# A change to a kernel

A Trainium2 kernel in raw Bass. Each change is traced through the code before it is run; then its result is given, and at the end why.

## The inputs

From the reference program:

~~~python
D_MODEL = 1024
BATCH = 1
SEQ = 256
DEPTH = 2
D_FF = 2816
HEAD_DIM_A = 64
N_HEADS_A = 8
N_KV_HEADS_A = 2
GROUP_A = N_HEADS_A // N_KV_HEADS_A
WINDOW = 128
BLOCK = 128
N_HEADS_B = 8
Q_LORA_RANK = 256
KV_LORA_RANK = 128
QK_NOPE_DIM = 64
QK_ROPE_DIM = 32
QK_DIM_B = QK_NOPE_DIM + QK_ROPE_DIM
V_DIM_B = 64
ROPE_BASE = 10000.0
WIDTH_A = N_HEADS_A * HEAD_DIM_A
WIDTH_B = N_HEADS_B * V_DIM_B
IN_SPLITS = (WIDTH_A, N_KV_HEADS_A * HEAD_DIM_A, N_KV_HEADS_A * HEAD_DIM_A,
             Q_LORA_RANK, KV_LORA_RANK, QK_ROPE_DIM, D_MODEL, D_MODEL)
IN_WIDTH = sum(IN_SPLITS)
IN_OFFSETS = tuple(int(o) for o in np.cumsum(IN_SPLITS)[:-1])
EPS = 1e-6
NEG = -1e30
kernel_name = "hybrid_swa_sink_mla_gated_macaron"
_drawn_inputs = setup_inputs
def setup_inputs(seed: int = 0) -> dict:
    key = jax.random.key(seed)
    ks = iter(jax.random.split(key, 32))
    L = DEPTH
    def w(shape, fan_in):
        return jax.random.normal(next(ks), shape, jnp.float32) * fan_in ** -0.5
    def gain(shape):
        return 1.0 + 0.02 * jax.random.normal(next(ks), shape, jnp.float32)
    x = jax.random.normal(next(ks), (BATCH, SEQ, D_MODEL), jnp.float32)
    start = jax.random.randint(next(ks), (BATCH, 1), 0, 4096, dtype=jnp.int32)
    positions = start + jnp.arange(SEQ, dtype=jnp.int32)[None, :]
    return {
        "x": x,
        "positions": positions,
        "ffn1_norm": gain((L, D_MODEL)),
        "ffn1_w_gate": w((L, D_MODEL, D_FF), D_MODEL),
        "ffn1_w_up": w((L, D_MODEL, D_FF), D_MODEL),
        "ffn1_w_down": w((L, D_FF, D_MODEL), D_FF),
        "mix_norm": gain((L, D_MODEL)),
        "w_in": w((L, D_MODEL, IN_WIDTH), D_MODEL),
        "swa_q_norm": gain((L, HEAD_DIM_A)),
        "swa_k_norm": gain((L, HEAD_DIM_A)),
        "swa_sinks": 0.5 * jax.random.normal(next(ks), (L, N_HEADS_A), jnp.float32),
        "mla_q_lora_norm": gain((L, Q_LORA_RANK)),
        "mla_w_uq": w((L, Q_LORA_RANK, N_HEADS_B * QK_DIM_B), Q_LORA_RANK),
        "mla_kv_lora_norm": gain((L, KV_LORA_RANK)),
        "mla_w_ukv": w((L, KV_LORA_RANK, N_HEADS_B * (QK_NOPE_DIM + V_DIM_B)), KV_LORA_RANK),
        "mla_q_norm": gain((L, QK_DIM_B)),
        "mla_k_norm": gain((L, QK_DIM_B)),
        "w_branch_a": w((L, WIDTH_A, D_MODEL), WIDTH_A),
        "w_branch_b": w((L, WIDTH_B, D_MODEL), WIDTH_B),
        "w_out": w((L, D_MODEL, D_MODEL), D_MODEL),
        "ffn2_norm": gain((L, D_MODEL)),
        "ffn2_w_gate": w((L, D_MODEL, D_FF), D_MODEL),
        "ffn2_w_up": w((L, D_MODEL, D_FF), D_MODEL),
        "ffn2_w_down": w((L, D_FF, D_MODEL), D_FF),
    }
def setup_inputs(seed=0):
    import zlib
    import numpy as np
    out = dict(_drawn_inputs(seed))
    spreads = {}
    factors = {'ffn1_norm': 4.458,
     'mix_norm': 6.258,
     'swa_q_norm': 8.0,
     'swa_k_norm': 8.0,
     'swa_sinks': 22.968,
     'mla_q_lora_norm': 8.0,
     'mla_kv_lora_norm': 8.0,
     'mla_q_norm': 8.0,
     'mla_k_norm': 8.0,
     'ffn2_norm': 5.159}
    for name, (base, spread) in spreads.items():
        noise = np.random.default_rng([zlib.crc32(name.encode()), seed]).standard_normal(out[name].shape)
        drawn = base * np.exp(spread * noise) if base else spread * noise
        out[name] = __import__('jax').numpy.asarray(drawn.astype(out[name].dtype))
    for name, factor in factors.items():
        out[name] = (out[name] * factor).astype(out[name].dtype)
    return out
~~~

## The kernel

This version passes the check below. Parts that the changes do not touch are left out, as marked.

~~~python
from contextlib import ExitStack
import numpy as np
import concourse.bass as bass
from concourse import mybir
F32 = mybir.dt.float32
F32R = mybir.dt.float32r
I32 = mybir.dt.int32
ALU = mybir.AluOpType
ACT = mybir.ActivationFunctionType
AX = mybir.AxisListType.X
P = 128
D_MODEL, SEQ, DEPTH, D_FF = 1024, 256, 2, 2816
TT = SEQ // P
KC = D_MODEL // P
HALF = 512
HA, DA, GA = 8, 64, 4
HB, NOPE, ROPE, VB = 8, 64, 32, 64
QKB = NOPE + ROPE
QRANK, KVRANK = 256, 128
EPS = 1e-6
NEG = -1e30
SCALE_A = DA ** -0.5
SCALE_B = float(np.float32(QKB ** -0.5))
FB = D_FF // P
GU_COLS = 2 * KC * P
DN_COLS = D_MODEL
PROJ_COLS = 512 + 128 + 128 + QRANK + KVRANK + ROPE
Q0, K0, V0, CQ0, CKV0, KR0 = 0, 512, 640, 768, 1024, 1152
UQ_COLS = QRANK // P * HB * QKB
UKV_COLS = HB * (NOPE + VB)
MIX = ([("proj", k) for k in range(KC)] + [("gate", j) for j in range(4)] + [("uq", 0), ("ukv", 0)]
       + [("gate", j) for j in range(4, KC)] + [("branch", j) for j in range(4)] + [("out", j) for j in range(4)])
UQ, UKV, GATE4, BRANCH, OUT = KC + 4, KC + 5, KC + 6, KC + 10, KC + 14
MIX_SLOTS = 3
MIX_COLS = {"proj": PROJ_COLS, "gate": GU_COLS, "uq": UQ_COLS, "ukv": UKV_COLS, "branch": GU_COLS, "out": GU_COLS}
MIX0 = FB
FFN2_0 = FB + len(MIX)
BLOCKS = 2 * FB + len(MIX)
def at_block(kind, j):
    return MIX0 + MIX.index((kind, j))
assert FB % 2 == 0 and BLOCKS % 2 == 0 and FFN2_0 % 2 == 0
GATE_BANK = (1, 2, 1, 2, 3, 2, 3, 2)
LATENT_BANK = (4, 5, 6, 7, 0, 1, 3, 2)
ROOT_STEPS = 9
RSQRT_SEED = float(0x5f3759df)
TWO_PI = 2 * np.pi
TWO_PI_PARTS = (6.28125, float(np.float32(TWO_PI - 6.28125) // 2 ** -20 * 2 ** -20), 0.0)
TWO_PI_PARTS = TWO_PI_PARTS[:2] + (float(np.float32(TWO_PI - TWO_PI_PARTS[0] - TWO_PI_PARTS[1])),)
HALF_PI = float(np.float32(np.pi / 2))
PI_IN = 3.1415925
ROUND = 1.5 * 2.0 ** 23
TAB_STEPS = 7 + 2 * 11
V_STEPS = 29
SEGS = 3
class Signal:
    def __init__(self, sem, per_layer, first=0):
        self.sem, self.per_layer, self.first = sem, per_layer, first
    def at(self, layer, k):
        return layer * self.per_layer + (k + 1 + self.first)
def build(nc, x_in, pos_in, cols_in, rows_in, w_ffn, w_proj, w_gate, w_uq, w_ukv, w_branch, w_out,
          masks_in, freq_in, out):
    with ExitStack() as ctx:
        def sb(name, shape, dt=F32):
            return ctx.enter_context(nc.sbuf_tensor(name, shape, dt))
        def signal(name, per_layer, first=0):
            return Signal(ctx.enter_context(nc.semaphore(name)), per_layer, first)
        w_raw = sb("w_raw", [P, MIX_SLOTS * GU_COLS])
        w_hi = sb("w_hi", [P, MIX_SLOTS * GU_COLS], F32R)
        w_lo = sb("w_lo", [P, MIX_SLOTS * GU_COLS], F32R)
        raw = [w_raw[:, i * (GU_COLS + DN_COLS):(i + 1) * (GU_COLS + DN_COLS)] for i in range(2)]
        wh_gu, wl_gu = ([w[:, i * GU_COLS:(i + 1) * GU_COLS] for i in range(2)] for w in (w_hi, w_lo))
        wh_d, wl_d = ([w[:, 2 * GU_COLS + i * DN_COLS:2 * GU_COLS + (i + 1) * DN_COLS] for i in range(2)]
                      for w in (w_hi, w_lo))
# ... lines 74 to 93 left out
        PT = qkB_PT[:, :].rearrange("p (h n) -> p h n", h=HB)
        qTB = sb("qTB", [QKB, HB, SEQ])
        kTB = sb("kTB", [QKB, HB, SEQ])
        S = sb("S", [P, HB, SEGS * P])
        O = sq[:, 0:TT * HB * VB].rearrange("p (t n) -> p t n", t=TT)
        oTh = sb("oTh", [P, 8, SEQ], F32R)
        oTl = sb("oTl", [P, 8, SEQ], F32R)
        SG = sb("SG", [P, KC, 2 * SEQ])
# ... lines 102 to 132 left out
        ps = ctx.enter_context(nc.psum_tensor("ps", [P, 8, HALF], F32))
# ... lines 134 to 187 left out
        b_ps = signal("b_ps", 8)
        bq_T = signal("bq_T", 4)
        bk_T = signal("bk_T", 4)
        s_ps = signal("s_ps", 2 * HB)
        s_sb = signal("s_sb", 2 * HB)
        top_done = signal("top_done", 4)
        p_done = signal("p_done", 2 * HB)
# ... lines 195 to 213 left out
        def _(sp):
            sp.dma_start(x[:, :, :], x_in.rearrange("b (t p) d -> p (b t) d", p=P)).then_inc(x_in_done.sem, 16)
            with sp.Fori(0, DEPTH) as l:
                def load_mix(k):
                    kind, j = MIX[k]
                    src = {"proj": w_proj, "gate": w_gate, "uq": w_uq, "ukv": w_ukv,
                           "branch": w_branch, "out": w_out}[kind]
                    count = sum(1 for other, _ in MIX if other == kind)
                    row = sp.snap(l * count + j)
                    if k < MIX_SLOTS:
                        sp.wait_ge(lo_d.sem, lo_d.at(l, FB - 2 + min(k, 1)))
                    else:
                        sp.wait_ge(lo_gu.sem, lo_gu.at(l, MIX0 + k - MIX_SLOTS))
                    sp.dma_start(mix_raw[k % MIX_SLOTS][:, 0:MIX_COLS[kind]], src[row])\
                      .then_inc(mix_in[k % MIX_SLOTS].sem, 16)
                def load_small(row):
                    sp.dma_start(cols[:, :], cols_in[row]).then_inc(small_in.sem, 16)
                    sp.dma_start(rows[:, :], rows_in[bass.ds(row, 1), :].to_broadcast([P, 2 * ROPE + HA]))\
                      .then_inc(small_in.sem, 16)
                def load_ffn(w, first):
                    with sp.Fori(0, (FB - first) // 2) as i:
                        for b in range(2):
                            row = sp.snap(l * (2 * FB) + i * 2 + (w * FB + b + first))
                            sp.wait_ge(lo_d.sem, l * (2 * FB) + i * 2 + (w * FB + b + first + 1))
                            sp.dma_start(raw[b], w_ffn[row]).then_inc(raw_in[b].sem, 16)
# ... lines 239 to 256 left out
        def _(pool):
# ... lines 258 to 264 left out
            def then(ins):
                step[0] += 1
                ins.then_inc(tab.sem, 1)
                pool.wait_ge(tab.sem, step[0])
# ... lines 269 to 277 left out
            for q, shift in ((0, 0.25), (1, 0.0)):
# ... lines 279 to 282 left out
                for i, part in enumerate(TWO_PI_PARTS):
                    then(pool.tensor_scalar(ang[:, 6, :], ang[:, 3, :], -part, None, ALU.mult))
                    then(pool.tensor_tensor(ang[:, 4 + i % 2, :], ang[:, 6, :], rest, ALU.add))
                    rest = ang[:, 4 + i % 2, :]
                then(pool.tensor_scalar(ang[:, 5, :], rest, HALF_PI if q == 0 else 0.0, PI_IN, ALU.add, ALU.min))
                then(pool.tensor_scalar(turn[:, q, :], ang[:, 5, :], -PI_IN, None, ALU.max))
            assert step[0] == TAB_STEPS
# ... lines 290 to 295 left out
        def _(act):
# ... lines 297 to 308 left out
            with act.Fori(0, DEPTH) as l:
                def split_mix(k):
                    m, ncols = k % MIX_SLOTS, MIX_COLS[MIX[k][0]]
                    act.wait_ge(mix_in[m].sem, l * mix_in[m].per_layer + 16 * (k // MIX_SLOTS + 1))
                    if k < 2:
                        act.wait_ge(gu_used.sem, gu_used.at(l, MIX0 + k - 2))
                    elif k == 2:
                        act.wait_ge(d_used.sem, d_used.at(l, FB - 1))
                    else:
                        act.wait_ge(gu_used.sem, gu_used.at(l, MIX0 + k - MIX_SLOTS))
                    act.activation(mix_hi[m][:, 0:ncols], mix_raw[m][:, 0:ncols], ACT.Copy).then_inc(hi_gu.sem, 1)
                def split_gu(i2, o, e, b):
                    act.wait_ge(raw_in[b].sem, l * (16 * FB) + i2 * 8 + 16 * (e // 2 + 1))
                    act.wait_ge(gu_used.sem, l * BLOCKS + i2 + (o + 1))
                    act.activation(wh_gu[b], raw[b][:, 0:GU_COLS], ACT.Copy).then_inc(hi_gu.sem, 1)
                def split_d(i2, e, b):
                    act.wait_ge(d_used.sem, l * (2 * FB) + i2 + (e + 1))
                    act.activation(wh_d[b], raw[b][:, GU_COLS:], ACT.Copy).then_inc(hi_d.sem, 1)
                def swiglu(i2, o, e, b):
                    act.wait_ge(gu_used.sem, l * BLOCKS + i2 + (o + 3))
                    act.activation(silu[:, b, :], ps[:, b, 0:SEQ], ACT.Silu).then_inc(silu_done.sem, 1)
                    act.wait_ge(prod_done.sem, l * (2 * FB) + i2 + (e + 3))
                    act.activation(aTh[:, b, :], prod[:, b, :], ACT.Copy).then_inc(a_hi.sem, 1)
# ... lines 332 to 370 left out
                for t in range(TT):
                    act.activation(proj[:, t, 0:HALF], ps[:, 4 + 2 * t, :], ACT.Copy).then_inc(proj_act.sem, 1)
                def gate_tanh(j):
                    act.wait_ge(gu_used.sem, gu_used.at(l, at_block("gate", j)))
                    act.activation(SG[:, j, :], ps[:, GATE_BANK[j], :], ACT.Tanh, scale=0.5).then_inc(tanh_done.sem, 1)
                split_mix(KC + 2)
                gate_tanh(0)
                split_mix(KC + 3)
                for c in range(3):
                    if c != 1:
                        act.wait_ge(c_ps.sem, c_ps.at(l, c // 2))
                    src = ps[:, 3, c * SEQ:(c + 1) * SEQ] if c < 2 else ps[:, 0, 0:SEQ]
                    ins = act.activation(oTh[:, c, :], src, ACT.Copy, scale=cols[:, c:c + 1])
                    if c != 0:
                        ins.then_inc(c_hi.sem, 1)
                gate_tanh(1)
                split_mix(UQ)
                gate_tanh(2)
                act.wait_ge(a_ps.sem, a_ps.at(l, 0))
                for c in range(2):
# ... lines 391 to 393 left out
                split_mix(UKV)
                gate_tanh(3)
                split_mix(GATE4)
                act.wait_ge(gu_used.sem, gu_used.at(l, at_block("uq", 0)))
# ... lines 398 to 404 left out
                act.activation(sq[:, 0:2 * HALF].rearrange("p (b n) -> p b n", b=2), ps[:, 0:2, :], ACT.Square)\
                   .then_inc(k_sq.sem, 1)
                split_mix(GATE4 + 2)
                def exps(br, heads):
                    for h in heads:
                        act.wait_ge(top_done.sem, top_done.at(l, 2 * br + h // 4))
                        for t, (a, b) in enumerate(((0, P), (P, SEGS * P))):
                            ins = act.activation(S[:, h, a:b], S[:, h, a:b], ACT.Exp, bias=ntop[:, 2 * h + t:2 * h + t + 1],
                                                 scale=(SCALE_A, SCALE_B)[br], accum_out=den[:, 2 * h + t:2 * h + t + 1])
                        ins.then_inc(p_done.sem, 1)
                def copy_pt(br):
                    for h in range(4):
                        act.wait_ge(pt_ps.sem, pt_ps.at(l, br * HB + h))
                        act.activation(PT[:, h, :], ps[:, 4 + h % 4, 0:SEGS * P], ACT.Copy).then_inc(pt_act.sem, 1)
                def o_high(br):
                    for c in range(2):
                        act.wait_ge(ot_ps.sem, ot_ps.at(l, 2 * br + c))
                        act.activation(oTh[:, 4 * br + 2 * c:4 * br + 2 * c + 2, :].rearrange("p c n -> p (c n)"),
                                       ps[:, 4 * br + c, :], ACT.Copy).then_inc(ot_hi.sem, 1)
                gate_tanh(4)
                split_mix(GATE4 + 3)
                exps(0, range(4))
                gate_tanh(5)
                gate_tanh(6)
                for f in range(4):
                    act.wait_ge(b_ps.sem, b_ps.at(l, f))
                    act.activation(qTB[:, 2 * f:2 * f + 2, :].rearrange("p h n -> p (h n)"), ps[0:QKB, LATENT_BANK[f], :],
                                   ACT.Copy, scale=cols[0:QKB, 5:6]).then_inc(bq_T.sem, 1)
                    exps(0, (4 + f,))
                act.activation(esink[:, :], sinkx, ACT.Exp).then_inc(sink_out.sem, 1)
                copy_pt(0)
                split_mix(BRANCH)
                split_mix(BRANCH + 1)
                o_high(0)
                exps(1, range(4))
                gate_tanh(7)
                exps(1, range(4, HB))
                copy_pt(1)
                split_mix(BRANCH + 2)
                split_mix(BRANCH + 3)
                o_high(1)
                split_mix(OUT)
                for p, following in enumerate((OUT + 1, None, OUT + 2, OUT + 3)):
                    act.wait_ge(merged.sem, merged.at(l, p))
                    act.activation(hTh[:, 2 * p:2 * p + 2, :].rearrange("p c n -> p (c n)"), merge[:, p % 2, :], ACT.Copy)\
                       .then_inc(m_hi.sem, 1)
                    if following is not None:
                        split_mix(following)
                ffn(1, FFN2_0)
        @block.vector
        def _(dve):
            dve.wait_ge(ident_in.sem, 16)
            with dve.Fori(0, DEPTH) as l:
                def split_mix(k):
                    m, ncols = k % MIX_SLOTS, MIX_COLS[MIX[k][0]]
                    dve.wait_ge(hi_gu.sem, hi_gu.at(l, MIX0 + k))
                    dve.tensor_tensor(mix_lo[m][:, 0:ncols], mix_raw[m][:, 0:ncols], mix_hi[m][:, 0:ncols].bitcast(F32),
                                      ALU.subtract).then_inc(lo_gu.sem, 1)
                def split_gu(i2, o, b):
                    dve.wait_ge(hi_gu.sem, l * BLOCKS + i2 + (o + 1))
                    dve.tensor_tensor(wl_gu[b], raw[b][:, 0:GU_COLS], wh_gu[b].bitcast(F32), ALU.subtract)\
                       .then_inc(lo_gu.sem, 1)
                def split_d(i2, e, b):
                    dve.wait_ge(hi_d.sem, l * (2 * FB) + i2 + (e + 1))
                    dve.tensor_tensor(wl_d[b], raw[b][:, GU_COLS:], wh_d[b].bitcast(F32), ALU.subtract)\
                       .then_inc(lo_d.sem, 1)
                def swiglu(i2, e, b):
                    dve.wait_ge(silu_done.sem, l * (2 * FB) + i2 + (e + 1))
                    dve.tensor_tensor(prod[:, b, :], silu[:, b, :], ps[:, b, SEQ:2 * SEQ], ALU.mult)\
                       .then_inc(prod_done.sem, 1)
                    dve.wait_ge(a_hi.sem, l * (2 * FB) + i2 + (e + 1))
                    dve.tensor_tensor(aTl[:, b, :], prod[:, b, :], aTh[:, b, :].bitcast(F32), ALU.subtract)\
                       .then_inc(a_lo.sem, 1)
                def residual(n, factor):
                    for t in range(TT):
                        for h in range(2):
                            if 2 * t + h < 3:
                                dve.wait_ge(acc_done.sem, acc_done.at(l, 3 * n + 2 * t + h))
                            elif n == 1:
                                dve.wait_ge(gu_used.sem, gu_used.at(l, FFN2_0 - 1))
                            else:
                                dve.wait_ge(d_used.sem, d_used.at(l, FB * (n // 2 + 1) - 1))
                            part = x[:, t, h * HALF:(h + 1) * HALF]
                            dve.scalar_tensor_tensor(out=part, in0=ps[:, 4 + 2 * t + h, :], scalar=factor, in1=part,
                                                     op0=ALU.mult, op1=ALU.add).then_inc(x_done.sem, 1)
# ... lines 490 to 492 left out
                    def then(ins):
                        ins.then_inc(root_step.sem, 1)
                        dve.wait_ge(root_step.sem, root_step.at(l, n * ROOT_STEPS + done[0]))
                        done[0] += 1
# ... lines 497 to 513 left out
                def norm(n, split_next):
                    inverse_roots(n)
                    split_next()
                    dve.wait_ge(small_in.sem, small_in.per_layer * (l + 1))
                    for c in range(KC):
                        if c % 2 == 0:
                            dve.wait_ge(ht_hi.sem, ht_hi.at(l, 4 * n + c // 2))
                        ins = dve.scalar_tensor_tensor(out=hTl[:, c, :], in0=ps[:, c // 2, (c % 2) * SEQ:(c % 2 + 1) * SEQ],
                                                 scalar=cols[:, 7 + n * KC + c:8 + n * KC + c],
                                                 in1=hTh[:, c, :].bitcast(F32), op0=ALU.mult, op1=ALU.subtract)
                        if c % 2:
                            ins.then_inc(ht_lo.sem, 1)
# ... lines 526 to 543 left out
                def then(ins):
                    ins.then_inc(v.sem, 1)
                    dve.wait_ge(v.sem, v.at(l, chain[0]))
                    chain[0] += 1
# ... lines 548 to 577 left out
                dve.tensor_tensor(qk, qk, rsA.rearrange("p (t h) -> p t h", t=TT).unsqueeze(3)
                                  .to_broadcast([P, TT, 10, DA]), ALU.mult).then_inc(a_norm.sem, 1)
                split_mix(KC + 3)
                for c in range(3):
                    if c != 1:
                        dve.wait_ge(c_hi.sem, c_hi.at(l, c // 2))
                    src = ps[:, 3, c * SEQ:(c + 1) * SEQ] if c < 2 else ps[:, 0, 0:SEQ]
                    ins = dve.scalar_tensor_tensor(out=oTl[:, c, :], in0=src, scalar=cols[:, c:c + 1],
                                                   in1=oTh[:, c, :].bitcast(F32), op0=ALU.mult, op1=ALU.subtract)
                    if c != 0:
                        ins.then_inc(c_lo.sem, 1)
                split_mix(UQ)
                dve.wait_ge(trig_done.sem, trig_done.at(l, 0))
                for q in range(2):
                    low, high = (rows[:, q * ROPE + i:q * ROPE + i + 16].unsqueeze(1).to_broadcast([P, TT, 16])
                                 for i in (0, 16))
                    dve.tensor_tensor(cg[:, q, :, 0:16], trig[:, 0, :, :], low, ALU.mult)
                    dve.tensor_tensor(cg[:, q, :, 16:32], trig[:, 0, :, :], high, ALU.mult)
                    dve.scalar_tensor_tensor(out=sg[:, q, :, 0:16], in0=trig[:, 1, :, :], scalar=-1.0, in1=high,
                                             op0=ALU.mult, op1=ALU.mult)
                    dve.tensor_tensor(sg[:, q, :, 16:32], trig[:, 1, :, :], low, ALU.mult)
                then(dve.tensor_scalar(sink8[:, :], rows[:, 2 * ROPE:], 1.0 / SCALE_A, None, ALU.mult))
                kr = proj[:, :, KR0:PROJ_COLS]
                dve.tensor_tensor(krt[:, 0, :, :], kr, cg[:, 1, :, :], ALU.mult)
                dve.tensor_tensor(krt[:, 1, :, 0:16], kr[:, :, 16:32], sg[:, 1, :, 0:16], ALU.mult)
                then(dve.tensor_tensor(krt[:, 1, :, 16:32], kr[:, :, 0:16], sg[:, 1, :, 16:32], ALU.mult))
                then(dve.tensor_tensor(krr[:, :, :], krt[:, 0, :, :], krt[:, 1, :, :], ALU.add))
                then(dve.tensor_tensor(krt[:, 0, :, :], kr, kr, ALU.mult))
                then(dve.tensor_reduce(ssR, krt[:, 0, :, :], AX, ALU.add))
                split_mix(UKV)
                def scores(br):
                    for h in range(HB):
                        dve.wait_ge(s_ps.sem, s_ps.at(l, br * HB + h))
                        src = ps[:, 4 + h % 4, 0:SEGS * P]
                        if br == 0:
                            slope = 2.0 ** (-8.0 * (h + 1) / HA) / SCALE_A
                            ins = dve.scalar_tensor_tensor(out=S[:, h, :], in0=negdist[:, :], scalar=slope, in1=src,
                                                           op0=ALU.mult, op1=ALU.add)
                        else:
                            ins = dve.tensor_tensor(S[:, h, :], src, maskB[:, :], ALU.add)
                        ins.then_inc(s_sb.sem, 1)
                def tops(br, half):
                    g = HB // 2
                    heads, cells = slice(half * g, (half + 1) * g), slice(half * g * TT, (half + 1) * g * TT)
                    dve.wait_ge(s_sb.sem, s_sb.at(l, br * HB + heads.stop - 1))
                    m = mx[:, heads.start * SEGS:heads.stop * SEGS]
                    then(dve.tensor_reduce(m, S[:, heads, :].rearrange("p h (s k) -> p (h s) k", k=P), AX, ALU.max))
                    m3 = m.rearrange("p (h s) -> p h s", s=SEGS)
                    t2 = top[:, cells].rearrange("p (h t) -> p h t", t=TT)
                    if br == 0:
                        dve.tensor_tensor(t2[:, :, 0], m3[:, :, 0], sink8[:, heads], ALU.max)
                        then(dve.tensor_tensor(m3[:, :, 1], m3[:, :, 1], sink8[:, heads], ALU.max))
                    else:
                        then(dve.tensor_copy(t2[:, :, 0], m3[:, :, 0]))
                    then(dve.tensor_tensor(t2[:, :, 1], m3[:, :, 1], m3[:, :, 2], ALU.max))
                    ins = dve.tensor_scalar(ntop[:, cells], top[:, cells], -(SCALE_A, SCALE_B)[br], None, ALU.mult)
                    if br == 0:
                        then(ins)
                        ins = dve.tensor_tensor(sinkx[:, cells].rearrange("p (h t) -> p h t", t=TT),
                                                ntop[:, cells].rearrange("p (h t) -> p h t", t=TT),
                                                rows[:, 2 * ROPE + heads.start:2 * ROPE + heads.stop].unsqueeze(2)
                                                .to_broadcast([P, g, TT]), ALU.add)
                    ins.then_inc(top_done.sem, 1)
                dve.wait_ge(tab.sem, TAB_STEPS)
                scores(0)
                split_mix(GATE4)
                dve.wait_ge(q_sq.sem, q_sq.at(l, 0))
                dve.tensor_reduce(ssQ, sq[:, :].rearrange("p (h d) -> p h d", d=QKB), AX, ALU.add).then_inc(q_ss.sem, 1)
                dve.wait_ge(q_ss.sem, q_ss.at(l, 0))
                dve.tensor_scalar(varQ, ssQ, 1.0 / QKB, EPS, ALU.mult, ALU.add).then_inc(q_var.sem, 1)
                split_mix(GATE4 + 1)
                dve.wait_ge(k_sq.sem, k_sq.at(l, 0))
                then(dve.tensor_reduce(ssK, sq[:, 0:2 * HALF].rearrange("p (h d) -> p h d", d=NOPE), AX, ALU.add))
                ssK2 = ssK.rearrange("p (t h) -> p t h", t=TT)
                then(dve.tensor_tensor(ssK2, ssK2, ssR.unsqueeze(2).to_broadcast([P, TT, HB]), ALU.add))
                dve.tensor_scalar(varK, ssK, 1.0 / QKB, EPS, ALU.mult, ALU.add).then_inc(k_var.sem, 1)
                split_mix(GATE4 + 2)
                tops(0, 0)
                dve.wait_ge(q_rs.sem, q_rs.at(l, 0))
                then(dve.tensor_tensor(qB.rearrange("p t (b h d) -> p (t b) h d", b=2, d=QKB),
                                       ps[:, 4:8, 0:HB * QKB // 2].rearrange("p b (h d) -> p b h d", d=QKB),
                                       rsQ.rearrange("p (b h) -> p b h", b=4).unsqueeze(3).to_broadcast([P, 4, 4, QKB]),
                                       ALU.mult))
                qh = qB.rearrange("p t (h d) -> p t h d", d=QKB)
                rot = [sq[:, i * 512:(i + 1) * 512].rearrange("p (t h d) -> p t h d", t=TT, h=HB) for i in range(2)]
                for t in range(TT):
                    dve.tensor_tensor(rot[0][:, t], qh[:, t, :, NOPE:], cg[:, 0, t, :].unsqueeze(1).to_broadcast([P, HB, ROPE]),
                                      ALU.mult)
                    dve.tensor_tensor(rot[1][:, t, :, 0:16], qh[:, t, :, NOPE + 16:],
                                      sg[:, 0, t, 0:16].unsqueeze(1).to_broadcast([P, HB, 16]), ALU.mult)
                    ins = dve.tensor_tensor(rot[1][:, t, :, 16:32], qh[:, t, :, NOPE:NOPE + 16],
                                            sg[:, 0, t, 16:32].unsqueeze(1).to_broadcast([P, HB, 16]), ALU.mult)
                then(ins)
                dve.tensor_tensor(qh[:, :, :, NOPE:], rot[0], rot[1], ALU.add).then_inc(q_rot.sem, 1)
                dve.wait_ge(k_rs.sem, k_rs.at(l, 0))
# ... lines 673 to 679 left out
                split_mix(GATE4 + 3)
                def row_sums(br):
                    dve.wait_ge(p_done.sem, p_done.at(l, br * HB + HB - 1))
                    if br == 0:
                        dve.wait_ge(sink_out.sem, sink_out.at(l, 0))
                        then(dve.tensor_tensor(den, den, esink[:, :], ALU.add))
                    dve.reciprocal(rden2[:, br, :], den).then_inc(rden_done.sem, 1)
                def copy_pt(br):
                    for h in range(4, HB):
                        dve.wait_ge(pt_ps.sem, pt_ps.at(l, br * HB + h))
                        dve.tensor_copy(PT[:, h, :], ps[:, 4 + h % 4, 0:SEGS * P]).then_inc(pt_dve.sem, 1)
                def o_scale(br):
                    dve.wait_ge(rden_done.sem, rden_done.at(l, br))
                    r2 = rden2[:, br, :].rearrange("p (h t) -> p h t", t=TT)
                    for t in range(TT):
                        dve.wait_ge(o_ps.sem, o_ps.at(l, 2 * br + t))
                        dve.tensor_tensor(O[:, t, :].rearrange("p (h d) -> p h d", d=VB),
                                          ps[:, t, :].rearrange("p (h d) -> p h d", d=VB),
                                          r2[:, :, t].unsqueeze(2).to_broadcast([P, HB, VB]), ALU.mult)\
                           .then_inc(o_done.sem, 1)
                def o_low(br):
                    for c in range(2):
                        dve.wait_ge(ot_hi.sem, ot_hi.at(l, 2 * br + c))
                        part = slice(4 * br + 2 * c, 4 * br + 2 * c + 2)
                        dve.tensor_tensor(oTl[:, part, :].rearrange("p c n -> p (c n)"), ps[:, 4 * br + c, :],
                                          oTh[:, part, :].rearrange("p c n -> p (c n)").bitcast(F32),
                                          ALU.subtract).then_inc(ot_lo.sem, 1)
                def branch_ready(br, p):
                    if p % 2 == 0:
                        dve.wait_ge(br_ps.sem, br_ps.at(l, br * 2 + p // 2))
                    else:
                        dve.wait_ge(gu_used.sem, gu_used.at(l, MIX0 + BRANCH + br * 2 + p // 2))
                def gate_a(p):
                    branch_ready(0, p)
                    dve.wait_ge(tanh_done.sem, tanh_done.at(l, 2 * p + 1))
                    part = SG[:, 2 * p:2 * p + 2, 0:SEQ]
                    dve.scalar_tensor_tensor(out=part, in0=part, scalar=1.0, in1=ps[:, p, :].rearrange("p (c n) -> p c n", c=2),
                                             op0=ALU.add, op1=ALU.mult).then_inc(gated_a.sem, 1)
                def merge_b(p):
                    branch_ready(1, p)
                    m = merge[:, p % 2, :]
                    m2 = m.rearrange("p (c n) -> p c n", c=2)
                    dve.scalar_tensor_tensor(out=m2, in0=SG[:, 2 * p:2 * p + 2, SEQ:], scalar=1.0,
                                             in1=ps[:, p, :].rearrange("p (c n) -> p c n", c=2),
                                             op0=ALU.add, op1=ALU.mult).then_inc(gated_b.sem, 1)
                    dve.wait_ge(gated_b.sem, gated_b.at(l, p))
                    dve.tensor_tensor(m2, m2, SG[:, 2 * p:2 * p + 2, 0:SEQ], ALU.add).then_inc(merged.sem, 1)
                    dve.wait_ge(m_hi.sem, m_hi.at(l, p))
                    dve.tensor_tensor(hTl[:, 2 * p:2 * p + 2, :].rearrange("p c n -> p (c n)"), m,
                                      hTh[:, 2 * p:2 * p + 2, :].rearrange("p c n -> p (c n)").bitcast(F32), ALU.subtract)\
                       .then_inc(m_lo.sem, 1)
                for f in range(4):
                    dve.wait_ge(b_ps.sem, b_ps.at(l, 4 + f))
                    dve.tensor_scalar(kTB[:, 2 * f:2 * f + 2, :].rearrange("p h n -> p (h n)"),
                                      ps[0:QKB, LATENT_BANK[4 + f], :], cols[0:QKB, 6:7], None, ALU.mult)\
                       .then_inc(bk_T.sem, 1)
                copy_pt(0)
                row_sums(0)
                o_scale(0)
                scores(1)
                split_mix(BRANCH)
                tops(1, 0)
                o_low(0)
                tops(1, 1)
                split_mix(BRANCH + 1)
                gate_a(0)
                gate_a(1)
                copy_pt(1)
                split_mix(BRANCH + 2)
                row_sums(1)
                o_scale(1)
                split_mix(BRANCH + 3)
                gate_a(2)
                o_low(1)
                gate_a(3)
                split_mix(OUT)
                merge_b(0)
                merge_b(1)
                split_mix(OUT + 1)
                merge_b(2)
                merge_b(3)
                split_mix(OUT + 2)
                split_mix(OUT + 3)
                assert chain[0] == v.per_layer, chain[0]
                ffn(1, FFN2_0)
                residual(2, 0.5)
        @block.tensor
        def _(pe):
            def mm(dst, w, m, start, stop):
                return pe.matmul(dst, w, m, start=start, stop=stop, skip_group_check=True)
            def weight_by_act(dst, wh, wl, mh, ml, start, stop):
                mm(dst, wh, mh, start, False)
                mm(dst, wh, ml, False, False)
                return mm(dst, wl, mh, False, stop)
            def act_by_weight(dst, ah, al, wh, wl, start, stop):
                mm(dst, ah, wh, start, False)
                mm(dst, ah, wl, False, False)
                return mm(dst, al, wh, False, stop)
            def keep_warm(n):
                for _ in range(n):
                    pe.matmul(ps[:, 2, 0:P], ident[:, :], ident[:, :], start=True, stop=True, skip_group_check=True)
            pe.wait_ge(ident_in.sem, 16)
            keep_warm(30)
            with pe.Fori(0, DEPTH) as l:
                def norm_transpose(n):
                    keep_warm(11)
                    pe.wait_ge(diag_done.sem, diag_done.at(l, TT * n + TT - 1))
                    for c in range(KC):
                        for t in range(TT):
                            ins = mm(ps[:, c // 2, (c % 2) * SEQ + t * P:(c % 2) * SEQ + (t + 1) * P],
                                     x[:, t, c * P:(c + 1) * P], diag[:, t, :], True, True)
                        if c % 2:
                            ins.then_inc(ht_ps.sem, 1)
                def block_ready(o):
                    pe.wait_ge(lo_gu.sem, lo_gu.at(l, o))
                    return mix_hi[(o - MIX0) % MIX_SLOTS], mix_lo[(o - MIX0) % MIX_SLOTS]
                def gate_up(i2, o, e, b, first=False):
                    pe.wait_ge(lo_gu.sem, l * BLOCKS + i2 + (o + 3))
                    pe.wait_ge(prod_done.sem, l * (2 * FB) + i2 + (e + 1))
                    for s in range(2):
                        for k in range(KC):
                            if first and s == 0 and k % 2 == 0:
                                pe.wait_ge(ht_lo.sem, ht_lo.at(l, first - 1 + k // 2))
                            c = (s * KC + k) * P
                            ins = weight_by_act(ps[:, b, s * SEQ:(s + 1) * SEQ], wh_gu[b][:, c:c + P], wl_gu[b][:, c:c + P],
                                                hTh[:, k, :], hTl[:, k, :], k == 0, k == KC - 1)
                    ins.then_inc(gu_used.sem, 1)
                def down(i2, e, b, start=False, stop=False):
                    pe.wait_ge(lo_d.sem, l * (2 * FB) + i2 + (e + 3))
                    pe.wait_ge(a_lo.sem, l * (2 * FB) + i2 + (e + 1))
                    for t in range(TT):
                        for h in range(2):
                            ins = act_by_weight(ps[:, 4 + 2 * t + h, :], aTh[:, b, t * P:(t + 1) * P],
                                                aTl[:, b, t * P:(t + 1) * P], wh_d[b][:, h * HALF:(h + 1) * HALF],
                                                wl_d[b][:, h * HALF:(h + 1) * HALF], start, stop)
                            if stop and 2 * t + h < 3:
                                ins.then_inc(acc_done.sem, 1)
                    ins.then_inc(d_used.sem, 1)
                def ffn(w, o0):
                    e0 = w * FB
                    norm_transpose(2 * w)
                    gate_up(0, o0, e0, 0, first=8 * w + 1)
                    gate_up(0, o0 + 1, e0 + 1, 1)
                    down(0, e0, 0, start=True)
                    with pe.Fori(0, FB // 2 - 1) as i:
                        for b in range(2):
                            gate_up(i * 2, o0 + 2 + b, e0 + 2 + b, b)
                            down(i * 2, e0 + 1 + b, 1 - b)
                    down(0, e0 + FB - 1, 1, stop=True)
                ffn(0, 0)
                norm_transpose(1)
                for k in range(KC):
# ... lines 832 to 835 left out
                    for t in range(TT):
                        for g, (a, b) in enumerate(((0, 512), (512, 1024), (1024, PROJ_COLS))):
                            dst = ps[:, 4 + 2 * t + g, :] if g < 2 else ps[:, 0, t * (b - a):(t + 1) * (b - a)]
                            ins = act_by_weight(dst, hTh[:, k, t * P:(t + 1) * P], hTl[:, k, t * P:(t + 1) * P],
                                                hi[:, a:b], lo[:, a:b],
                                                k == 0 and not (g == 2 and t == 1), k == KC - 1)
                    ins.then_inc(gu_used.sem, 1)
                def gates(j):
                    hi, lo = block_ready(at_block("gate", j))
                    if j in (2, 3, 6, 7):
                        pe.wait_ge(tanh_done.sem, tanh_done.at(l, j - 2))
                    elif j in (4, 5):
                        pe.wait_ge(v_copied.sem, v_copied.at(l, j - 4))
                    for s in range(2):
                        for c in range(KC):
                            a = (s * KC + c) * P
                            ins = weight_by_act(ps[:, GATE_BANK[j], s * SEQ:(s + 1) * SEQ], hi[:, a:a + P], lo[:, a:a + P],
                                                hTh[:, c, :], hTl[:, c, :], c == 0, c == KC - 1)
                    ins.then_inc(gu_used.sem, 1)
                gates(0)
                gates(1)
                pe.wait_ge(c_norm.sem, c_norm.at(l, 0))
                for c in range(3):
                    for t in range(TT):
                        dst = ps[:, 3, c * SEQ + t * P:c * SEQ + (t + 1) * P] if c < 2 else ps[:, 0, t * P:(t + 1) * P]
                        ins = pe.transpose(dst, proj[:, t, CQ0 + c * P:CQ0 + (c + 1) * P], ident[:, :])
                    if c > 0:
                        ins.then_inc(c_ps.sem, 1)
                gates(2)
                pe.wait_ge(a_norm.sem, a_norm.at(l, 0))
                for c in range(5):
                    for t in range(TT):
                        ins = pe.transpose(ps[:, 4 + c // 2, (c % 2) * SEQ + t * P:(c % 2) * SEQ + (t + 1) * P],
                                           proj[:, t, c * P:(c + 1) * P], ident[:, :])
                ins.then_inc(a_ps.sem, 1)
                gates(3)
                def scores(br):
                    for h in range(HB):
                        if h >= 4:
                            pe.wait_ge(s_sb.sem, s_sb.at(l, br * HB + h - 4))
                        elif br == 0:
                            pe.wait_ge(a_T.sem, a_T.at(l, 2))
                        else:
                            pe.wait_ge(pt_dve.sem, pt_dve.at(l, h))
                        if br == 0:
                            r = slice(DA * (h // GA), DA * (h // GA + 1))
                            q, k = qTA[r, h % GA, :], kTA[r, :]
                        else:
                            q, k = qTB[:, h, :], kTB[:, h, :]
                        mm(ps[:, 4 + h % 4, 0:P], q[:, 0:P], k[:, 0:P], True, True)
                        mm(ps[:, 4 + h % 4, P:SEGS * P], q[:, P:SEQ], k, True, True).then_inc(s_ps.sem, 1)
                scores(0)
                hi, lo = block_ready(at_block("uq", 0))
                pe.wait_ge(c_lo.sem, c_lo.at(l, 1))
                pe.wait_ge(s_sb.sem, s_sb.at(l, HB - 1))
                half = HB * QKB // 2
                for t in range(TT):
                    for h in range(2):
                        for c in range(2):
                            a = c * HB * QKB + h * half
                            ins = act_by_weight(ps[:, 4 + 2 * t + h, 0:half], oTh[:, c, t * P:(t + 1) * P],
                                                oTl[:, c, t * P:(t + 1) * P], hi[:, a:a + half],
                                                lo[:, a:a + half], c == 0, c == 1)
                ins.then_inc(gu_used.sem, 1)
                hi, lo = block_ready(at_block("ukv", 0))
                pe.wait_ge(tanh_done.sem, tanh_done.at(l, 3))
                for t in range(TT):
                    for h, bank in enumerate(((0, 3), (1, 2))[t]):
                        ins = act_by_weight(ps[:, bank, :], oTh[:, 2, t * P:(t + 1) * P], oTl[:, 2, t * P:(t + 1) * P],
                                            hi[:, h * HALF:(h + 1) * HALF], lo[:, h * HALF:(h + 1) * HALF],
                                            True, True)
                ins.then_inc(gu_used.sem, 1)
                gates(4)
                gates(5)
                def transpose_p(br):
                    for h in range(HB):
                        pe.wait_ge(p_done.sem, p_done.at(l, br * HB + h))
                        if h >= 4:
                            pe.wait_ge(pt_act.sem, pt_act.at(l, br * 4 + h - 4))
                        elif br == 0:
                            pe.wait_ge(bq_T.sem, bq_T.at(l, h))
                        for s in range(SEGS):
                            ins = pe.transpose(ps[:, 4 + h % 4, s * P:(s + 1) * P], S[:, h, s * P:(s + 1) * P], ident[:, :])
                        ins.then_inc(pt_ps.sem, 1)
                def values(br):
                    for h in range(HB):
                        done = (pt_act, pt_dve)[h // 4]
                        pe.wait_ge(done.sem, done.at(l, br * 4 + h % 4))
                        for t in range(TT):
                            dst = ps[:, t, h * VB:(h + 1) * VB]
                            for i, seg in enumerate(((0,), (1, 2))[t]):
                                if br == 0:
                                    val = proj[:, i, V0 + DA * (h // GA):V0 + DA * (h // GA + 1)]
                                else:
                                    val = vB[:, i, h * VB:(h + 1) * VB]
                                ins = mm(dst, PT[:, h, seg * P:(seg + 1) * P], val, i == 0, i == t)
                            if h == HB - 1:
                                ins.then_inc(o_ps.sem, 1)
                def transpose_o(br):
                    pe.wait_ge(o_done.sem, o_done.at(l, 2 * br + TT - 1))
                    for t in range(TT):
                        for c in range(4):
                            ins = pe.transpose(ps[:, 4 * br + c // 2, (c % 2) * SEQ + t * P:(c % 2) * SEQ + (t + 1) * P],
                                               O[:, t, c * P:(c + 1) * P], ident[:, :])
                            if t == TT - 1 and c % 2:
                                ins.then_inc(ot_ps.sem, 1)
                gates(6)
                pe.wait_ge(q_rot.sem, q_rot.at(l, 0))
                for f in range(8):
                    if f == 4:
                        pe.wait_ge(k_norm.sem, k_norm.at(l, 0))
                    if f == 6:
                        pe.wait_ge(tanh_done.sem, tanh_done.at(l, 6))
                    for h in (2 * (f % 4), 2 * (f % 4) + 1):
                        for t in range(TT):
                            src = (qB if f < 4 else kB)[:, t, h * QKB:(h + 1) * QKB]
                            ins = pe.transpose(ps[0:QKB, LATENT_BANK[f], (h % 2) * SEQ + t * P:(h % 2) * SEQ + (t + 1) * P],
                                               src, ident[:, :])
                    ins.then_inc(b_ps.sem, 1)
                def branches(br, p):
                    hi, lo = block_ready(MIX0 + BRANCH + 2 * br + p // 2)
                    for j in range(2):
                        for c in range(4):
                            a = (((p % 2) * 2 + j) * 4 + c) * P
                            ins = weight_by_act(ps[:, p, j * SEQ:(j + 1) * SEQ], hi[:, a:a + P], lo[:, a:a + P],
                                                oTh[:, 4 * br + c, :], oTl[:, 4 * br + c, :], c == 0, c == 3)
                    ins.then_inc((br_ps, gu_used)[p % 2].sem, 1)
                transpose_p(0)
                pe.wait_ge(bk_T.sem, bk_T.at(l, 3))
                values(0)
                scores(1)
                transpose_o(0)
                gates(7)
                pe.wait_ge(ot_lo.sem, ot_lo.at(l, 1))
                branches(0, 0)
                branches(0, 1)
                transpose_p(1)
                pe.wait_ge(gated_a.sem, gated_a.at(l, 1))
                values(1)
                pe.wait_ge(tanh_done.sem, tanh_done.at(l, 7))
                branches(0, 2)
                transpose_o(1)
                branches(0, 3)
                pe.wait_ge(ot_lo.sem, ot_lo.at(l, 3))
                branches(1, 0)
                branches(1, 1)
                pe.wait_ge(gated_a.sem, gated_a.at(l, 3))
                branches(1, 2)
                branches(1, 3)
                for j in range(4):
                    hi, lo = block_ready(MIX0 + OUT + j)
                    pe.wait_ge(m_lo.sem, m_lo.at(l, j))
                    for t in range(TT):
                        for h in range(2):
                            for c in range(2):
                                a = c * D_MODEL + h * HALF
                                ins = act_by_weight(ps[:, 4 + 2 * t + h, :], hTh[:, 2 * j + c, t * P:(t + 1) * P],
                                                    hTl[:, 2 * j + c, t * P:(t + 1) * P], hi[:, a:a + HALF],
                                                    lo[:, a:a + HALF], j == 0 and c == 0, j == 3 and c == 1)
                            if j == 3 and 2 * t + h < 3:
                                ins.then_inc(acc_done.sem, 1)
                    ins.then_inc(gu_used.sem, 1)
                ffn(1, FFN2_0)
def kernel(**inputs):
# ... lines 1000 to 1003 left out
    def tiles(w, cols):
        n = w.shape[2] // cols
        return w.reshape(L, w.shape[1] // P, P, n, cols).transpose(0, 3, 2, 1, 4)
    def ffn_blocks(name):
        gate, up = (tiles(a[f"{name}_w_{part}"], P).reshape(L, FB, P, KC * P) for part in ("gate", "up"))
        down = a[f"{name}_w_down"].reshape(L, FB, P, D_MODEL)
        return np.concatenate([gate, up, down], axis=3)
    order = np.arange(HA).reshape(2, GA).T.ravel()
    w_in = a["w_in"]
    q_cols = w_in[:, :, :HA * DA].reshape(L, D_MODEL, HA, DA)[:, :, order].reshape(L, D_MODEL, HA * DA)
    gates = w_in[:, :, PROJ_COLS:]
    gate_blocks = np.concatenate([tiles(gates[:, :, :D_MODEL], P).reshape(L, KC, P, KC * P),
                                  tiles(gates[:, :, D_MODEL:], P).reshape(L, KC, P, KC * P)], axis=3)
    ukv = a["mla_w_ukv"].reshape(L, KVRANK, HB, NOPE + VB)
    branch = np.stack([tiles(a["w_branch_a"], P), tiles(a["w_branch_b"], P)], axis=1)
# ... lines 1019 to 1029 left out
    arrays = {
# ... lines 1031 to 1046 left out
        "inv_freq": np.tile((10000.0 ** (-np.arange(16, dtype=f32) / f32(16))).astype(f32), (P, 1)),
# ... lines 1048 to 1050 left out
    args = [nc.dram_tensor(f"in_{k}", v.shape, mybir.dt.from_np(v.dtype), kind="ExternalInput").ap() for k, v in arrays.items()]
    args.append(nc.dram_tensor("out", (1, SEQ, D_MODEL), F32, kind="ExternalOutput").ap())
# ... lines 1053 to 1055 left out
~~~

## The check

Each version is built for the chip and then run in the instruction-level simulator with its race detector on. The run must end, and the outputs must be finite and agree with the reference within bounds. A version can fail by a data race, a semaphore race, a deadlock, NaN or inf, wrong values, a read of memory that it has not written, or a refusal by the build. The simulator fills memory that was never written with NaN and refuses most reads of bytes that still belong to an earlier tile.

## Change 1, to the kernel above

~~~diff
--- before.py
+++ after.py
@@ -40,7 +40,7 @@
     return MIX0 + MIX.index((kind, j))
 assert FB % 2 == 0 and BLOCKS % 2 == 0 and FFN2_0 % 2 == 0
 GATE_BANK = (1, 2, 1, 2, 3, 2, 3, 2)
-LATENT_BANK = (4, 5, 6, 7, 0, 1, 3, 2)
+LATENT_BANK = (4, 5, 6, 7, 0, 1, 3, 4)
 ROOT_STEPS = 9
 RSQRT_SEED = float(0x5f3759df)
 TWO_PI = 2 * np.pi
@@ -432,13 +432,12 @@
                                    ACT.Copy, scale=cols[0:QKB, 5:6]).then_inc(bq_T.sem, 1)
                     exps(0, (4 + f,))
                 act.activation(esink[:, :], sinkx, ACT.Exp).then_inc(sink_out.sem, 1)
+                split_mix(BRANCH)
                 copy_pt(0)
-                split_mix(BRANCH)
+                gate_tanh(7)
                 split_mix(BRANCH + 1)
                 o_high(0)
-                exps(1, range(4))
-                gate_tanh(7)
-                exps(1, range(4, HB))
+                exps(1, range(HB))
                 copy_pt(1)
                 split_mix(BRANCH + 2)
                 split_mix(BRANCH + 3)
@@ -605,8 +604,8 @@
                 then(dve.tensor_tensor(krt[:, 0, :, :], kr, kr, ALU.mult))
                 then(dve.tensor_reduce(ssR, krt[:, 0, :, :], AX, ALU.add))
                 split_mix(UKV)
-                def scores(br):
-                    for h in range(HB):
+                def scores(br, heads):
+                    for h in heads:
                         dve.wait_ge(s_ps.sem, s_ps.at(l, br * HB + h))
                         src = ps[:, 4 + h % 4, 0:SEGS * P]
                         if br == 0:
@@ -639,7 +638,7 @@
                                                 .to_broadcast([P, g, TT]), ALU.add)
                     ins.then_inc(top_done.sem, 1)
                 dve.wait_ge(tab.sem, TAB_STEPS)
-                scores(0)
+                scores(0, range(HB))
                 split_mix(GATE4)
                 dve.wait_ge(q_sq.sem, q_sq.at(l, 0))
                 dve.tensor_reduce(ssQ, sq[:, :].rearrange("p (h d) -> p h d", d=QKB), AX, ALU.add).then_inc(q_ss.sem, 1)
@@ -733,13 +732,14 @@
                     dve.tensor_scalar(kTB[:, 2 * f:2 * f + 2, :].rearrange("p h n -> p (h n)"),
                                       ps[0:QKB, LATENT_BANK[4 + f], :], cols[0:QKB, 6:7], None, ALU.mult)\
                        .then_inc(bk_T.sem, 1)
+                row_sums(0)
+                split_mix(BRANCH)
                 copy_pt(0)
-                row_sums(0)
                 o_scale(0)
-                scores(1)
-                split_mix(BRANCH)
+                scores(1, range(4))
                 tops(1, 0)
                 o_low(0)
+                scores(1, range(4, HB))
                 tops(1, 1)
                 split_mix(BRANCH + 1)
                 gate_a(0)
@@ -869,8 +869,8 @@
                                            proj[:, t, c * P:(c + 1) * P], ident[:, :])
                 ins.then_inc(a_ps.sem, 1)
                 gates(3)
-                def scores(br):
-                    for h in range(HB):
+                def scores(br, heads):
+                    for h in heads:
                         if h >= 4:
                             pe.wait_ge(s_sb.sem, s_sb.at(l, br * HB + h - 4))
                         elif br == 0:
@@ -884,7 +884,7 @@
                             q, k = qTB[:, h, :], kTB[:, h, :]
                         mm(ps[:, 4 + h % 4, 0:P], q[:, 0:P], k[:, 0:P], True, True)
                         mm(ps[:, 4 + h % 4, P:SEGS * P], q[:, P:SEQ], k, True, True).then_inc(s_ps.sem, 1)
-                scores(0)
+                scores(0, range(HB))
                 hi, lo = block_ready(at_block("uq", 0))
                 pe.wait_ge(c_lo.sem, c_lo.at(l, 1))
                 pe.wait_ge(s_sb.sem, s_sb.at(l, HB - 1))
@@ -913,6 +913,8 @@
                         if h >= 4:
                             pe.wait_ge(pt_act.sem, pt_act.at(l, br * 4 + h - 4))
                         elif br == 0:
+                            if h == 0:
+                                pe.wait_ge(bk_T.sem, bk_T.at(l, 3))
                             pe.wait_ge(bq_T.sem, bq_T.at(l, h))
                         for s in range(SEGS):
                             ins = pe.transpose(ps[:, 4 + h % 4, s * P:(s + 1) * P], S[:, h, s * P:(s + 1) * P], ident[:, :])
@@ -946,6 +948,8 @@
                         pe.wait_ge(k_norm.sem, k_norm.at(l, 0))
                     if f == 6:
                         pe.wait_ge(tanh_done.sem, tanh_done.at(l, 6))
+                    if f == 7:
+                        pe.wait_ge(bq_T.sem, bq_T.at(l, 0))
                     for h in (2 * (f % 4), 2 * (f % 4) + 1):
                         for t in range(TT):
                             src = (qB if f < 4 else kB)[:, t, h * QKB:(h + 1) * QKB]
@@ -960,12 +964,12 @@
                             ins = weight_by_act(ps[:, p, j * SEQ:(j + 1) * SEQ], hi[:, a:a + P], lo[:, a:a + P],
                                                 oTh[:, 4 * br + c, :], oTl[:, 4 * br + c, :], c == 0, c == 3)
                     ins.then_inc((br_ps, gu_used)[p % 2].sem, 1)
+                gates(7)
                 transpose_p(0)
-                pe.wait_ge(bk_T.sem, bk_T.at(l, 3))
                 values(0)
-                scores(1)
+                scores(1, range(4))
                 transpose_o(0)
-                gates(7)
+                scores(1, range(4, HB))
                 pe.wait_ge(ot_lo.sem, ot_lo.at(l, 1))
                 branches(0, 0)
                 branches(0, 1)
~~~

### Trace

1. The hunks in order.
 - `LATENT_BANK` entry 7 changes from 2 to 4, so latent transpose f=7 and its DVE read move from PSUM bank 2 to bank 4.
 - ACT: `split_mix(BRANCH)` goes before `copy_pt(0)`; `gate_tanh(7)` goes before `split_mix(BRANCH + 1)`; `exps(1, ...)` becomes one run of 8 heads.
 - DVE and PE `scores` take a list of heads; br 0 still uses all 8.
 - DVE: `row_sums(0)` and `split_mix(BRANCH)` precede `copy_pt(0)`; `scores(1)` is cut into heads 0-3, then `tops(1, 0)` and `o_low(0)`, then heads 4-7.
 - PE `transpose_p(0)`: the `bk_T` wait moves to h=0 from just before `values(0)`.
 - PE latents: f=7 gains a wait on `bq_T`, index 0.
 - PE: `gates(7)` moves before `transpose_p(0)`; `transpose_o(0)` sits between the halves of `scores(1)`.

2. Bank 4 for f=7. Does the new transpose overwrite something still unread? f=0 wrote bank 4, and ACT reads it into `qTB` with `.then_inc(bq_T.sem, 1)`. The new `pe.wait_ge(bq_T.sem, bq_T.at(l, 0))` closes that. DVE then reads f=7 from `LATENT_BANK[7]`=4 after `b_ps` index 7 and increments `bk_T` index 3. The next bank 4 writer is `transpose_p(0)` h=0, which waits on `bk_T.at(l, 3)`. Both sides are ordered, and the wait cannot cycle, since ACT needs only `b_ps` index 0 for that copy.

3. `gates(7)` in bank 2. Its earlier tenant is gate 5, and `j in (2, 3, 6, 7)` waits for `tanh_done` index 5, which closes the overwrite. Latent f=7 no longer occupies bank 2. The weights are block 17: `block_ready` needs `lo_gu` for 17, and both split calls for `GATE4 + 3` come earlier on ACT and DVE. Releases of `gu_used` stay in the order 16, 17, then the branch blocks. `branches(0, 2)` in bank 2 still waits for `tanh_done` index 7.

4. The moved splits. BRANCH is k=18, slot 0. ACT waits for `gu_used` at block 15 (gate 5), and the load waits for `lo_gu` 15; both occur before the latents end. BRANCH+1 is k=19, waiting on block 16 (gate 6). BRANCH+2 is k=20, waiting on block 17. `hi_gu` order on ACT and `lo_gu` order on DVE remain 17, 18, 19, 20. No count shifts.

5. `row_sums(0)` before `copy_pt(0)`. It waits for `p_done` index 7 and `sink_out`. ACT reaches both after the loop over `b_ps` indices 0-3, without any DVE step that follows `row_sums(0)`. PE `transpose_p(0)` needs `bk_T` index 3, which DVE gives before `row_sums(0)`. No cycle. The order of `then` calls is still `row_sums(0)`, `tops(1, 0)`, `tops(1, 1)`, so the `v` chain keeps its total. `den` is next written by `exps(1)`, which follows `top_done` index 2, after DVE has waited on `rden_done` in `o_scale(0)`.

6. `values(0)` in banks 0 and 1. Latents f=4 and f=5 were there; their reader is the `kTB` loop. The removed wait on `bk_T` index 3 reappears at h=0 of `transpose_p(0)`, earlier on the same PE stream, so it covers `values(0)` and also the read of `kTB` in `scores(1)`. `PT` is a view of `qkB_PT`; the first copy into it follows `pt_ps` index 0, and the Trainium skill's TensorE page states that matmuls start and complete in program order, so f=7 has finished by then.

7. Deadlock over the cut `scores(1)`. PE heads 0-3 wait for `pt_dve` 0-3; DVE supplies these in `copy_pt(0)`. `transpose_o(0)` waits for `o_done` index 1; DVE supplies it before `scores(1, range(4))`. ACT `o_high(0)` then releases `o_low(0)`; before it, ACT needs `gu_used` 17 and 16, already issued on PE. PE heads 4-7 wait for `s_sb` of heads 0-3, supplied before `o_low(0)`. All waits can be met.

8. First trip of `transpose_p(1)`, h=0, bank 4. Its last tenant is head 4 of `scores(1)`, since `4 + h % 4` is 4 for h=4. The reader is DVE: `ins = dve.tensor_tensor(S[:, h, :], src, maskB[:, :], ALU.add)`, with `s_sb` index 8+4=12. What makes PE wait for that read? In `transpose_p`, h=0 with br 1 takes neither the `h >= 4` arm nor the `br == 0` arm. The only wait is `p_done.at(l, 8)`.

9. What `p_done` index 8 implies. ACT `exps(1, ...)` for h=0 waits on `top_done.at(l, 2 + 0)`, index 2, raised by `tops(1, 0)`. That call waits only for `s_sb` index 11, heads 0-3. In the new DVE order `tops(1, 0)` and `o_low(0)` both come before `scores(1, range(4, HB))`. Index 2 therefore says nothing about the DVE read of head 4.

10. Other PE waits between the head 4 score and `transpose_p(1)`. `scores(1, range(4, HB))` waits only for `s_sb` 8-11. Then `ot_lo` index 1: DVE raises it in `o_low(0)`, now before the reads of heads 4-7; earlier it followed all eight, and this was the ordering edge. `branches(0, 0)` and `branches(0, 1)` wait on `block_ready(MIX0 + BRANCH)`, raised by a DVE split that is also earlier. The `gated_a` wait comes after `transpose_p(1)`. No edge from the DVE reads of heads 4-7 reaches PE.

11. Following trips. h=1, 2, 3 write banks 5, 6, 7 behind `p_done` 9, 10, 11, all under `top_done` index 2, so they have the same gap against heads 5, 6, 7. At h=4 `p_done` index 12 needs `top_done` index 3, after `s_sb` 15, so the later half is ordered. The exposed pair is a TensorE write and a VectorE read of the same bank and partitions; the Trainium skill's PSUM page warns that hardware does not arbitrate this and that it raises a collision error. The 48 branch matmuls between may delay the write in practice, but supply no ordering.

12. Rest of the chain. `transpose_o(0)` in banks 0 and 1 is behind `o_done`, and `branches(0, 0)` behind `ot_lo` index 1. `S[:, h]` rewritten by `scores(1)` follows `s_ps`, which follows the br 0 transposes on PE. Lines 673 to 679 and the buffer declarations are left out; the finding does not rest on them.

13. Weighing. The bank moves, gate 7, splits and waits close. The unordered pair in steps 8 to 11 exists in the dependency graph on every schedule, whatever the timing, and is the sole fault found. The forecast is a data race in PSUM banks 4-7 between DVE's read of scores for heads 4-7 of branch 1 and PE's `transpose_p(1)` of heads 0-3.

Verdict before the run: it fails with a data race (chance of passing: 4 in 100).

### Result

The version failed with a data race.

~~~text
PsumBankConflict: PSUM bank conflict (core 0): PE WRITE(ps) and the earlier DVE READ(ps) both use PSUM bank 4, partitions 0-31, and nothing orders them: the earlier instruction is DVE instruction #237 and engine PE is only synchronized with DVE instructions through #236.
Prior Instruction I-1652 : DVE TensorTensor wait:S[s_ps]>=R[DVE_tmp_1649] out=[dt.float32@S_set+1536:[[3072, 128], [1, 384]]] in=[dt.float32@ps_set+2048:[[4096, 128], [1, 384]], dt.float32@maskB_set:[[384, 128], [1, 384]]] op=AluOpType.add  update:S[s_sb]++1
Current Instruction I-3277 :  PE Matmult wait:S[p_done]>=R[PE_tmp_3203] out=[dt.float32@ps_set+2048:[[4096, 128], [1, 128]]] in=[dt.float32@ident_set:[[128, 128], [1, 128]], dt.float32@S_set:[[3072, 128], [1, 128]]] start_tensor_calc=True stop_tensor_calc=True is_transpose=True tile_size=(128, 128) tile_position=(0, 0) 
~~~

## Trying a fix

Steps 8 to 10 found it. `S_set+1536` is 4*384, head 4; `ps_set+2048` is 4*512, bank 4. DVE #237 is that read, with PE ordered only through #236, consistent with `ot_lo` after `o_low(0)`. The `transpose_p(1)` heads 0-3 need `s_sb` indices 12-15.

~~~diff
--- before.py
+++ after.py
@@ -917,4 +917,6 @@
                                 pe.wait_ge(bk_T.sem, bk_T.at(l, 3))
                             pe.wait_ge(bq_T.sem, bq_T.at(l, h))
+                        else:
+                            pe.wait_ge(s_sb.sem, s_sb.at(l, HB + 4 + h))
                         for s in range(SEGS):
                             ins = pe.transpose(ps[:, 4 + h % 4, s * P:(s + 1) * P], S[:, h, s * P:(s + 1) * P], ident[:, :])
~~~

Each write of banks 4-7 by heads 0-3 of `transpose_p(1)` now follows the DVE read of heads 4-7 in the same bank. DVE reaches `s_sb` 12-15 after `o_low(0)`, needing only `s_ps` signals already issued on PE, so no cycle arises. No increment is added, so every count stays. Heads 4-7 remain behind `top_done` index 3. The remaining risk is a second fault hidden behind this one, perhaps in a left-out line. Chance of passing: 93 in 100.

The patched version passed the check.

The pass confirms that the missing order was the fault under this check; the patched version was not run on a chip. The patch cures it: each of the four waits orders one reused bank behind its DVE read. It takes back no part of the change, and the only overlap it removes is the racing one. Heads 1 to 3, the same slip in banks 5 to 7, are covered, but no run tested their waits alone.

## Why change 1 failed

The deciding rule is the one the PSUM page and the check share: accesses by two engines to one bank and quadrant must be ordered, and the hardware does not arbitrate.

In the earlier kernel all eight DVE score reads preceded `tops(1, 0)` and `o_low(0)`, so both `top_done` index 2 and `ot_lo` index 1 covered them. No PE wait named the reads of heads 4 to 7 directly.

A chip is exposed too: an overlap raises a collision, and a late read takes the new contents. How often that happens was not measured.

The trace in hindsight. Steps 8 to 10 decided it, and their finding that no edge reaches PE holds. Step 10 is wrong to call `ot_lo` index 1 "the ordering edge" of the earlier kernel. `p_done` index 8, through `top_done` index 2, also ordered those reads, and so did the `lo_gu` wait for BRANCH, whose DVE split then followed all eight reads. Step 11's extension to banks 5 to 7 is shown by no message, but the indices 13 to 15 in the patched version cover them.

Step 5's claim of no cycle rested partly on left-out lines: `exps(0, (4 + f,))` needs `top_done` index 1, and its producer is not printed. The pass of the patched version, which keeps the moves of steps 2 to 7, settles those doubts for the check.

To carry over. When a loop of PSUM reads is split and a later signal moves between the halves, recheck each reuse of a bank that relied on that signal: a semaphore from the first half does not cover the second half's reads.
